# A change to a kernel

A Trainium2 kernel in Tile. Each change is traced through the code before it is run; then its result is given, and at the end why.

## The inputs

From the reference program:

~~~python
D_MODEL = 2048
BATCH = 1
SEQ = 256
DEPTH = 1
N_META = 16
BLOCK = 128
PAD = BLOCK - N_META
MIX_W = D_MODEL
GROUP_W = MIX_W // 4
SSM_W = GROUP_W
SSM_H = 16
SSM_G = SSM_W // SSM_H
SSM_P = 64
ML_HEADS = 4
ML_DH = GROUP_W // ML_HEADS
ML_CONV = 4
FX_HEADS = 4
FX_DH = GROUP_W // FX_HEADS
POOL_WINDOWS = (2, 4, 8, 16)
POOL_GW = GROUP_W // len(POOL_WINDOWS)
D_FF = 4 * D_MODEL
EPS = 1e-6
NEG = -1e30
IN_SPLIT = (SSM_W, GROUP_W, GROUP_W, GROUP_W, GROUP_W, ML_HEADS, ML_HEADS, GROUP_W, GROUP_W, GROUP_W, FX_HEADS, GROUP_W)
IN_COLS = sum(IN_SPLIT)
F32 = jnp.float32
_first_inputs = first_inputs
_narrow_inputs = first_inputs
DEPTH_2 = 2
MLA_HEADS = 8
MLA_NOPE_DIM = 128
MLA_ROPE_DIM = 64
MLA_V_DIM = 128
Q_LORA_RANK = 512
KV_LORA_RANK = 256
MLA_WIDTH = MLA_HEADS * MLA_V_DIM
RET_HEADS = 8
RET_QK_DIM = 128
RET_V_DIM = 128
RET_WIDTH = RET_HEADS * RET_V_DIM
RET_CHUNK = 128
MIX_WIDTH = MLA_WIDTH + RET_WIDTH
D_FF_2 = 4 * D_MODEL
Q_BLOCK = 128
def setup_inputs(seed=0):
    out = dict(first_inputs(seed))
    for name, value in second_inputs(seed + 1).items():
        if name != "x":
            out[name + "_2"] = value
    return out
def setup_inputs(seed=0):
    import zlib
    import numpy as np
    out = dict(_drawn_inputs(seed))
    spreads = {}
    factors = {'attn_norm_2': 8.0,
     'q_norm_2': 8.0,
     'kv_norm_2': 8.0,
     'w_uq_2': 4.157,
     'beta_attn_2': 64.0,
     'beta_ret_2': 8.0,
     'mlp_norm_2': 8.0,
     'final_norm_2': 7.726}
    for name, (base, spread) in spreads.items():
        noise = np.random.default_rng([zlib.crc32(name.encode()), seed]).standard_normal(out[name].shape)
        drawn = base * np.exp(spread * noise) if base else spread * noise
        out[name] = __import__('jax').numpy.asarray(drawn.astype(out[name].dtype))
    for name, factor in factors.items():
        out[name] = (out[name] * factor).astype(out[name].dtype)
    return out
~~~

## The kernel

This version passes the check below. Parts that the changes do not touch are left out, as marked.

~~~python
import math
import numpy as np
import concourse.bacc as bacc
import concourse.bass as bass
import concourse.tile as tile
from concourse import mybir
from concourse.bass_utils import run_bass_kernel_spmd
F32 = mybir.dt.float32
F32R = mybir.dt.float32r
I32 = mybir.dt.int32
AF = mybir.ActivationFunctionType
ALU = mybir.AluOpType
PSUM = bass.MemoryType.PSUM
P = 128
D = 2048
NK = D // P
T = 256
META = 16
L = T + META
# ... lines 20 to 23 left out
RB = ((0, META), (META, META + P), (META + P, L))
VEC = {}
_off = 0
for _n, _w in (
    ("g_pre_mix", 16), ("g_pre_ffn", 16), ("attn_norm0", 16), ("attn_norm1", 16),
# ... lines 29 to 31 left out
    ("lam_re", 16), ("lam_im", 16), ("log_dt", 16), ("gate_b", 1),
):
    VEC[_n] = (_off, _off + _w)
    _off += _w
NVEC = _off
CST = {}
# ... lines 38 to 44 stand in the diff
NCST = _off
class Kern:
    def __init__(self, tc, io):
        self.tc, self.nc, self.io = tc, tc.nc, io
        self.n = 0
    def nm(self, s):
        self.n += 1
        return f"{s}_{self.n}"
    def g(self, w=L, dt=F32):
        return self.gp.tile([P, w], dt, tag="g", name=self.nm("g"))
    def z2(self):
        return self.zp.tile([P, 512], F32, tag="z2", name=self.nm("z"), bufs=3)
    def mixed(self, k):
        self.mix[k] = self.g(T, F32R), self.g(T, F32R)
        return self.mix[k]
# ... lines 60 to 69 stand in the diff
    def cst(self, name, p0=0, p1=P):
        a, b = CST[name]
        return self.csts[p0:p1, a:b]
    def queue(self, aps):
        r = range(len(self.wlist), len(self.wlist) + len(aps))
        self.wlist.extend(aps)
        return list(r)
    def prefetch(self, i):
        nc = self.nc
        while self.wprep < len(self.wlist) and self.wprep <= i:
            j = self.wprep
            with self.tc.high_priority(self.boost):
                raw = self.wp.tile([P, 2048], F32, tag="wraw", name=f"wr{j}", bufs=self.rawbufs)
                nc.sync.dma_start(raw, self.wlist[j])
                hi = self.wp.tile([P, 2048], F32R, tag="whi", name=f"wh{j}", bufs=self.wbufs)
                lo = self.wp.tile([P, 2048], F32R, tag="wlo", name=f"wl{j}", bufs=self.wbufs)
                nc.scalar.copy(hi, raw)
                nc.vector.tensor_tensor(lo, raw, hi.bitcast(F32), op=ALU.subtract)
# ... lines 88 to 92 left out
    def split(self, hi, lo, src, scale=None, scale_is_vec=False):
        nc = self.nc
        if scale is None:
            nc.scalar.copy(hi, src)
            nc.vector.tensor_tensor(lo, src, hi.bitcast(F32), op=ALU.subtract)
        else:
            nc.scalar.activation(hi, src, AF.Copy, scale=scale)
            nc.vector.scalar_tensor_tensor(lo, src, scale, hi.bitcast(F32), op0=ALU.mult, op1=ALU.subtract)
    def dense_t(self, out, w, cols, xh, xl, kts):
        mm = self.nc.tensor.matmul
        hi, lo = w
        for j, k in enumerate(kts):
# ... lines 105 to 108 left out
    def dense_n(self, outs, w, xh, xl, ks, first, last, nt=512, c0=0, cs=512):
        mm = self.nc.tensor.matmul
        hi, lo = w
        for j, k in enumerate(ks):
            c = c0 + j * cs
            for tb, o in enumerate(outs):
# ... lines 115 to 137 left out
    def bcast_cols(self, out, cols):
        nc = self.nc
        pst = self.ps(out.shape[1])
        for col, rows, a, b in cols:
            dg = self.g(P)
            nc.vector.tensor_scalar(dg[:rows, :rows], self.cst("ident", 0, rows)[:, :rows], col, None, op0=ALU.mult)
            nc.tensor.matmul(pst[:, a:b], self.ones[:rows, :P], dg[:rows, :rows], start=True, stop=True)
# ... lines 145 to 151 stand in the diff
        self.vecs = self.cp.tile([P, NVEC], F32, name="vecs")
        self.ones = self.cp.tile([P, P], F32, name="ones")
        self.halfpi = self.cp.tile([P, 1], F32, name="halfpi")
        self.xh = self.xp.tile([P, NK, L], F32R, name="xh")
        self.xl = self.xp.tile([P, NK, L], F32R, name="xl")
        nc.scalar.dma_start(self.vecs, self.io["vecs"])
        nc.vector.memset(self.ones, 1.0)
        nc.vector.memset(self.halfpi, math.pi / 2)
    def xhk(self, a=0, b=L):
# ... lines 161 to 163 left out
    def exp_parts(self, x, n):
        nc = self.nc
        tt, ts, stt = nc.vector.tensor_tensor, nc.vector.tensor_scalar, nc.vector.scalar_tensor_tensor
        xc, k, r, p, s = (self.sp.tile([P, n], F32, tag="exp%d" % i, name=self.nm("e"), bufs=2) for i in range(5))
        ts(xc, x, -87.0, 88.0, op0=ALU.max, op1=ALU.min)
        ts(k, xc, 1.4426950408889634, None, op0=ALU.mult)
        self.round_turns(k, k)
        stt(r, k, -0.693359375, xc, op0=ALU.mult, op1=ALU.add)
        stt(r, k, 2.12194440e-4, r, op0=ALU.mult, op1=ALU.add)
        ts(p, r, 1.0 / 5040, None, op0=ALU.mult)
        for c in (1.0 / 720, 1.0 / 120, 1.0 / 24, 1.0 / 6, 0.5, 1.0):
            stt(p, p, c, r, op0=ALU.add, op1=ALU.mult)
        ts(s.bitcast(I32), k, 127.0, 8388608.0, op0=ALU.add, op1=ALU.mult)
        return p, s
    def mod2pi(self, x, n, w=None):
        nc = self.nc
        c1 = 6.28125
        c2 = float(np.float32(math.floor((2 * math.pi - c1) * 2 ** 21) / 2 ** 21))
        c3 = 2 * math.pi - c1 - c2
        k = self.sp.tile([P, n], F32, tag="mk%d" % n, name=self.nm("k"), bufs=1)
        nc.vector.tensor_scalar(k, x, 1.0 / (2 * math.pi), None, op0=ALU.mult)
        self.round_turns(k, k)
        for c in (c1, c2, c3):
            nc.vector.scalar_tensor_tensor(x, k, -c, x, op0=ALU.mult, op1=ALU.add)
        nc.vector.tensor_scalar(x, x, 3.1415925, -3.1415925, op0=ALU.min, op1=ALU.max)
    def ssm_scalars(self):
        nc = self.nc
        tt, ts, stt = nc.vector.tensor_tensor, nc.vector.tensor_scalar, nc.vector.scalar_tensor_tensor
        sp = self.sp
        def s():
            self.n += 1
            return sp.tile([P, 16], F32, name=self.nm("sc"), tag=self.nm("sc"), bufs=1)
# ... lines 196 to 198 left out
        stt(dt, p, 1.0, e, op0=ALU.add, op1=ALU.mult)
        x = s()
        tt(x, lre, dt, op=ALU.mult)
        p, e = self.exp_parts(x, 16)
        r, em1 = s(), s()
        stt(r, p, 1.0, e, op0=ALU.add, op1=ALU.mult)
        tt(em1, p, e, op=ALU.mult)
        stt(em1, e, -1.0, em1, op0=ALU.add, op1=ALU.add)
        th = s()
        tt(th, lim, dt, op=ALU.mult)
        self.mod2pi(th, 16)
        ab, sn, cs, hs = s(), s(), s(), s()
        nc.scalar.activation(ab, th, AF.Abs)
        nc.scalar.activation(sn, th, AF.Sin)
        nc.scalar.activation(cs, ab, AF.Sin, bias=self.halfpi, scale=-1.0)
        nc.scalar.activation(hs, th, AF.Sin, scale=0.5)
        f, f16, k = s(), s(), s()
        ts(f, th, 1.0 / (2 * math.pi), None, op0=ALU.mult)
        ts(f16, f, 16.0, None, op0=ALU.mult)
        self.round_turns(k, f16)
        tt(f16, f16, k, op=ALU.subtract)
        nre, nim = s(), s()
        tt(nre, em1, cs, op=ALU.mult)
        tt(hs, hs, hs, op=ALU.mult)
        stt(nre, hs, -2.0, nre, op0=ALU.mult, op1=ALU.add)
        tt(nim, r, sn, op=ALU.mult)
        den, a, b = s(), s(), s()
        tt(den, lre, lre, op=ALU.mult)
        tt(a, lim, lim, op=ALU.mult)
        tt(den, den, a, op=ALU.add)
        nc.vector.reciprocal(den, den)
        cre, cim = s(), s()
        tt(a, nre, lre, op=ALU.mult)
        tt(b, nim, lim, op=ALU.mult)
        tt(a, a, b, op=ALU.add)
        tt(cre, a, den, op=ALU.mult)
        tt(a, nim, lre, op=ALU.mult)
        tt(b, nre, lim, op=ALU.mult)
        tt(a, a, b, op=ALU.subtract)
        tt(cim, a, den, op=ALU.mult)
        self.r, self.f, self.f16 = r, f, f16
        ct = self.gp.tile([P, 2, 16, 32], F32, name="ct", tag="b4", bufs=self.b4)
        nc.scalar.dma_start(ct, self.io["ssm_c"])
        self.cpr = self.gp.tile([P, 16, 32], F32, name="cpr", bufs=1)
        self.cpi = self.gp.tile([P, 16, 32], F32, name="cpi", bufs=1)
        tmp = self.gp.tile([P, 16, 32], F32, name="ctmp", tag="b4", bufs=self.b4)
        br = cre[:, :, None].to_broadcast([P, 16, 32])
        bi = cim[:, :, None].to_broadcast([P, 16, 32])
        tt(self.cpr, ct[:, 0], br, op=ALU.mult)
        tt(tmp, ct[:, 1], bi, op=ALU.mult)
        tt(self.cpr, self.cpr, tmp, op=ALU.subtract)
        tt(self.cpi, ct[:, 0], bi, op=ALU.mult)
        tt(tmp, ct[:, 1], br, op=ALU.mult)
# ... lines 252 to 301 stand in the diff
        nc.vector.scalar_tensor_tensor(y, u[:, META:], self.vec("ssm_d", c), yps[:, :T], op0=ALU.mult, op1=ALU.add)
        nc.scalar.activation(q, y, AF.Square)
        nc.vector.tensor_scalar(q, q, 0.044715, 1.0, op0=ALU.mult, op1=ALU.add)
        nc.vector.tensor_tensor(q, q, y, op=ALU.mult)
        nc.scalar.activation(q, q, AF.Tanh, scale=math.sqrt(2 / math.pi))
        nc.vector.scalar_tensor_tensor(y, q, 1.0, y, op0=ALU.add, op1=ALU.mult)
        self.split(yh, yl, y, scale=0.5)
    def glu(self, chunk, half, yh, yl):
        nc = self.nc
        w = self.weight(chunk)
        for j in range(2):
            n = 2 * half + j
            pv, pg = self.dps()[:, :T], self.dps()[:, :T]
            self.dense_t(pv, w, lambda k: (2 * j * 4 + k) * P, lambda k: yh[k], lambda k: yl[k], range(4))
            self.dense_t(pg, w, lambda k: ((2 * j + 1) * 4 + k) * P, lambda k: yh[k], lambda k: yl[k], range(4))
            v, t = self.g(T), self.g(T)
            nc.scalar.activation(v, pv, AF.Identity, bias=self.hglub[:, n:n + 1], scale=0.5)
            nc.scalar.activation(t, pg, AF.Tanh, bias=self.hglub[:, 4 + n:5 + n], scale=0.5)
            nc.vector.scalar_tensor_tensor(v, t, 1.0, v, op0=ALU.add, op1=ALU.mult)
            self.split(*self.mixed(n), v)
    def gates(self, p, rsb):
        nc = self.nc
        tt, ts, stt = nc.vector.tensor_tensor, nc.vector.tensor_scalar, nc.vector.scalar_tensor_tensor
        f, e, cum = self.g(), self.g(), self.g()
        tt(f, p, rsb, op=ALU.mult)
        ts(f, f, self.vec("gate_b"), None, op0=ALU.add)
        nc.scalar.activation(e, f, AF.Abs)
        nc.scalar.activation(e, e, AF.Exp, scale=-1.0)
        nc.scalar.activation(e, e, AF.Ln, bias=1.0)
        stt(e, f, 0.0, e, op0=ALU.min, op1=ALU.subtract)
        nc.vector.tensor_tensor_scan(cum, self.ones[:, 0:1].to_broadcast([P, L]), e, 0.0, op0=ALU.mult, op1=ALU.add)
        cm, at = self.g()[:4], self.g()[:4]
        self.ncf = self.g()[:4]
        self.negm = self.g()[:4]
        nc.scalar.copy(cm, cum[32:36])
        nc.scalar.mul(self.ncf, cum[64:68], -1.0)
        tt(at, f[0:4], cm, op=ALU.subtract)
        nc.vector.tensor_tensor_scan(self.negm, at, at, 0.0, op0=ALU.max, op1=ALU.max)
        ts(self.negm, self.negm, -1.0, None, op0=ALU.mult)
        tt(cm, self.negm, cm, op=ALU.subtract)
        nc.scalar.activation(cm, cm, AF.Exp)
        pa = self.ps(20)
        id4 = self.cst("ident", 0, 4)[:, :4]
        for j, (a, b) in enumerate(RB):
# ... lines 346 to 349 left out
        nc.scalar.copy(self.am[:META, 0], pa[:META, 0:4])
        nc.scalar.copy(self.am[:, 1:3], pa[:, 4:12].rearrange("p (j h) -> p j h", j=2))
        self.expm = self.small([P, 2, 4], tag="gexpm", bufs=1)
        nc.scalar.copy(self.expm, pa[:, 12:20].rearrange("p (j h) -> p j h", j=2))
    def conv_silu(self, raw, tile_i, n0):
        nc = self.nc
        w = L - n0
        c, th = self.g(w), self.g(w)
        nc.scalar.activation(c, raw[:, 3 + n0:3 + L], AF.Copy, scale=self.vec("conv", 4 * tile_i + 3))
# ... lines 359 to 361 left out
        nc.scalar.activation(th, c, AF.Tanh, scale=0.5)
        nc.vector.scalar_tensor_tensor(c, th, 1.0, c, op0=ALU.add, op1=ALU.mult)
        return c
    def v_nat(self, ps, aug):
        nc = self.nc
        vt = self.g()
        nc.scalar.copy(vt, ps)
        pv = self.ps(3 * P)
        for j, (a, b) in enumerate(RB):
            nc.tensor.transpose(pv[:b - a, j * P:j * P + P], vt[:, a:b], self.cst("ident"))
        v = self.gp.tile([P, 3, P + 1], F32, tag="vn", name=self.nm("vn"), bufs=2)
        for j, (a, b) in enumerate(RB):
            n = b - a
            nc.scalar.activation(v[:n, j, :P], pv[:n, j * P:j * P + P], AF.Copy, scale=self.rs1[:n, j:j + 1])
# ... lines 376 to 378 left out
    def mlstm_head(self, h, q, k, v):
        nc = self.nc
        mm, stt = nc.tensor.matmul, nc.vector.scalar_tensor_tensor
        cs = 0.25 * P ** -0.5
        mask = self.cst("mask_st")
        bc = self.ps(T)
        mm(bc, self.cst("sel", 0, 4)[:, h * P:h * P + P], self.negm[:, META:], start=True, stop=True)
        s0 = self.ps(512)
        mm(s0[:META, :T], k[:, 0:META], q, start=True, stop=True)
        mm(s0[:, T:], k[:, META:META + P], q, start=True, stop=True)
        s1 = self.ps(P)
        mm(s1, k[:, META + P:L], q[:, P:], start=True, stop=True)
        ea, eb, ec = self.g(T), self.g(T), self.g(P)
        nc.scalar.activation(ea[:META], bc[:META], AF.Exp, bias=self.am[:META, 0, h:h + 1])
        stt(eb, bc, self.am[:, 1, h:h + 1], mask, op0=ALU.add, op1=ALU.add)
        nc.scalar.activation(eb, eb, AF.Exp)
        stt(ec, bc[:, P:], self.am[:, 2, h:h + 1], mask[:, :P], op0=ALU.add, op1=ALU.add)
        nc.scalar.activation(ec, ec, AF.Exp)
        stt(ea[:META], s0[:META, :T], cs, ea[:META], op0=ALU.mult, op1=ALU.mult)
        stt(eb, s0[:, T:], cs, eb, op0=ALU.mult, op1=ALU.mult)
        stt(ec, s1, cs, ec, op0=ALU.mult, op1=ALU.mult)
        num = self.ps(2 * (P + 1))
        for j in range(2):
            o = num[:, j * (P + 1):(j + 1) * (P + 1)]
            t = slice(j * P, j * P + P)
            mm(o, ea[:META, t], v[:META, 0], start=True, stop=False)
# ... lines 405 to 408 left out
        nc.scalar.copy(ns, num.rearrange("p (j c) -> p j c", j=2))
        for j in range(2):
            junk = self.g(P)
            nc.scalar.activation(junk, ns[:, j, :P], AF.Square, accum_out=self.mlss[:, j, h:h + 1])
            nc.vector.tensor_copy(self.mlden[:, j, h:h + 1], ns[:, j, P:P + 1])
        return ns
    def mlstm_finish(self, nums, so):
        nc = self.nc
        tt, ts = nc.vector.tensor_tensor, nc.vector.tensor_scalar
# ... lines 418 to 421 left out
        tt(r, r, em, op=ALU.max)
        nc.vector.reciprocal(r, r)
        tt(rr, r, r, op=ALU.mult)
        tt(rr, rr, ss, op=ALU.mult)
        y = self.rms(rr, 8, P)
        sc = self.small([P, 8])
        tt(sc, r, y, op=ALU.mult)
        for h in range(4):
            pt = self.ps(T)
            for j in range(2):
                hs = self.g(P)
                ts(hs, nums[h][:, j, :P], sc[:, 4 * j + h:4 * j + h + 1], None, op0=ALU.mult)
                nc.tensor.transpose(pt[:, j * P:j * P + P], hs, self.cst("ident"))
            x = self.g(T)
            nc.vector.scalar_tensor_tensor(x, so[h], 1.0, pt, op0=ALU.add, op1=ALU.mult)
            self.split(*self.mixed(4 + h), x, scale=self.hmlg[:, h:h + 1])
    def softmax_rows(self, s, ns, mask, scale, normalize):
# ... lines 439 to 442 left out
        nc.vector.tensor_scalar(mx, mx, -scale, None, op0=ALU.mult)
        nc.scalar.activation(p, p, AF.Exp, bias=mx, scale=scale, accum_out=sm)
# ... lines 445 to 448 left out
    def fox_head(self, h, q, k, v):
        nc = self.nc
        mm = nc.tensor.matmul
        id_ = self.cst("ident")
        ps = []
        for j in range(2):
            ns = META + P * (j + 1)
            s = self.ps(ns)
            mm(s, self.cst("sel", 0, 4)[:, h * P:h * P + P], self.ncf[:, :ns], start=True, stop=False)
            mm(s, q[:, j * P:j * P + P], k[:, :ns], start=False, stop=True)
            p, _ = self.softmax_rows(s, ns, self.cst("mask_ts")[:, L - ns:], 1.0, True)
            ps.append(p)
        t0, t1 = self.ps(512), self.ps(P)
        for j in range(2):
            nc.tensor.transpose(t0[:META, j * P:j * P + P], ps[j][:, 0:META], id_)
            nc.tensor.transpose(t0[:, T + j * P:T + j * P + P], ps[j][:, META:META + P], id_)
        nc.tensor.transpose(t1, ps[1][:, META + P:], id_)
        pa, pb, pc = self.g(T), self.g(T), self.g(P)
        nc.scalar.copy(pa[:META], t0[:META, :T])
        nc.vector.tensor_copy(pb, t0[:, T:])
        nc.scalar.copy(pc, t1)
        o = self.ps(T)
        mm(o, v[:META, 0, :P], pa[:META], start=True, stop=False)
        mm(o, v[:, 1, :P], pb, start=False, stop=False)
        mm(o[:, P:], v[:, 2, :P], pc, start=False, stop=True)
        self.split(*self.mixed(8 + h), o)
    def pool(self, i, u, pw):
        nc = self.nc
        w = 2 << i
        s, off = u, 0
        st = 1
        while st < w:
            nx = self.g()
            lo = META - (w - 1) + (2 * st - 1)
            nc.vector.tensor_tensor(nx[:, lo:], s[:, lo:], s[:, lo - st:L - st], op=ALU.add)
            s, st = nx, 2 * st
        d = self.g(T)
        nc.vector.scalar_tensor_tensor(d, s[:, META:], 1.0 / w, u[:, META:], op0=ALU.mult, op1=ALU.subtract)
        p = self.ps(T)
        nc.tensor.matmul(p, pw[:, i], d, start=True, stop=True)
        self.split(*self.mixed(12 + i), p, scale=self.vec("pool_scale", i))
    def block1_mix(self):
        nc, io = self.nc, self.io
        tt, stt = nc.vector.tensor_tensor, nc.vector.scalar_tensor_tensor
        self.mix = [None] * NK
        order = PROJ1[:4] + ["gate"] + PROJ1[4:]
        wi = {n: io["w_in"][i] for i, n in enumerate(PROJ1 + ["gate"])}
        chunk = dict(zip(order[:33], self.queue([wi[n] for n in order[:33]])))
        glu_c = self.queue([io["glu_w"][i] for i in range(2)])
        chunk.update(zip(order[33:], self.queue([wi[n] for n in order[33:]])))
        wo_c = self.queue([io["w_out"][cg, kg] for cg in range(4) for kg in self.wo_order])
        xts = []
        def load_x(c):
            xt = self.gp.tile([P, 2, L], F32, tag="b4", name=self.nm("xt"), bufs=self.b4)
            nc.sync.dma_start(xt, io["x_t"][:, 2 * c:2 * c + 2])
            xts.append(xt)
# ... lines 505 to 507 left out
            load_x(c)
        self.prefetch(1)
        for c in range(8):
            if c >= 4:
                load_x(c)
            for k in range(2):
# ... lines 514 to 520 stand in the diff
        for z in range(2):
            c = slice(1024 * z, 1024 * z + 1024)
            xt = self.gp.tile([P, 1024], F32, tag="b4", name=self.nm("xn"), bufs=self.b4)
            nc.scalar.dma_start(xt[:META], io["meta"][:, c])
# ... lines 525 to 531 stand in the diff
        self.rs1 = self.small([P, 3], tag="rs1", bufs=1)
        nc.vector.tensor_copy(self.rs1, rs)
        rsb = self.gp.tile([P, L], F32, name="rsb", bufs=1)
        self.bcast_cols(rsb, [(self.rs1[:b - a, j:j + 1], b - a, a, b) for j, (a, b) in enumerate(RB)])
        self.hglub = self.small([P, 8], tag="hglub", bufs=1)
        nc.vector.tensor_scalar(self.hglub, self.vec("glu_b", 0, 8), 0.5, None, op0=ALU.mult)
        self.hmlg = self.small([P, 4], tag="hmlg", bufs=1)
        nc.vector.tensor_scalar(self.hmlg, self.vec("ml_g", 0, 4), 0.5, None, op0=ALU.mult)
        self.mlss = self.small([P, 2, 4], tag="mlss", bufs=1)
        self.mlden = self.small([P, 2, 4], tag="mlden", bufs=1)
        def proj(name, a=0):
            p = self.dps()[:, :L - a]
            w = self.weight(chunk[name])
            xh, xl = self.xhk(a)
            self.dense_t(p, w, lambda k: k * P, xh, xl, range(NK))
            return p
        def evac(name, a=0, pad=0, scale=None):
            p = proj(name, a)
            if pad:
                t = self.gp.tile([P, 3 + L], F32, tag="cv", name=self.nm("cv"), bufs=3)
                nc.vector.memset(t[:, 0:3], 0.0)
# ... lines 553 to 574 stand in the diff
            q = self.conv_silu(evac(f"mq{h}", pad=3), h, META)
            k = self.conv_silu(evac(f"mk{h}", pad=3), 4 + h, 0)
            v = self.v_nat(proj(f"mv{h}"), True)
            o = evac(f"mo{h}", META)
            nc.scalar.activation(o, o, AF.Tanh, scale=0.5)
            so.append(o)
            nums.append(self.mlstm_head(h, q, k, v))
            ssm_group(h)
        self.mlstm_finish(nums, so)
        for h in range(4):
            q = evac(f"fq{h}", META, scale=P ** -0.5)
            k = evac(f"fk{h}")
            v = self.v_nat(proj(f"fv{h}"), False)
            self.fox_head(h, q, k, v)
# ... lines 589 to 594 stand in the diff
            self.pool(i, evac("pu%d" % i), pw)
        return wo_c
    def mixk(self):
        m = list(self.mix)
        return lambda k: m[k][0], lambda k: m[k][1]
    def to_x(self, cg, gain):
        nc = self.nc
        for k in range(4 * cg, 4 * cg + 4):
            pt = self.ps(T)
            for tb in range(2):
                nc.tensor.transpose(pt[:, tb * P:tb * P + P], self.X[:, tb, k * P:k * P + P], self.cst("ident"))
            self.split(self.xh[:, k, :T], self.xl[:, k, :T], pt, scale=self.vec(gain, k))
    def x_ssq(self, cg, ssq):
        nc = self.nc
        for tb in range(2):
            nc.scalar.activation(self.z2(), self.X[:, tb, 512 * cg:512 * cg + 512], AF.Square,
                                 accum_out=ssq[:, tb, cg:cg + 1])
    def rms_parts(self, ssq):
        s = self.small([P, 2])
        self.nc.vector.tensor_reduce(s, ssq, axis=mybir.AxisListType.X, op=ALU.add)
# ... lines 615 to 617 left out
    def post_norm(self, y, ssq_y, gain):
# ... lines 619 to 621 left out
        for cg in range(4):
            c = slice(512 * cg, 512 * cg + 512)
            for tb in range(2):
                x = self.X[:, tb, c]
# ... lines 626 to 629 left out
    def take(self, cg, src, y, ssq, gi):
        nc = self.nc
        gb = self.z2()
        nc.scalar.dma_start(gb, self.io["g_post"][:, gi, 512 * cg:512 * cg + 512])
        for tb in range(2):
            nc.scalar.activation(self.z2(), src[tb], AF.Square, accum_out=ssq[:, tb, cg:cg + 1])
            nc.vector.tensor_tensor(y(tb, cg), src[tb], gb, op=ALU.mult)
    def ffn(self, up, down, rs, done):
        nc = self.nc
        xh, xl = self.xhk(0, T)
        hht = self.yp.tile([P, NK, T], F32R, name=self.nm("hh"), tag="hh", bufs=1)
        hlt = self.yp.tile([P, NK, T], F32R, name=self.nm("hl"), tag="hl", bufs=1)
        hh, hl = (lambda k: hht[:, k]), (lambda k: hlt[:, k])
        for qt in range(4):
            for c in range(4):
# ... lines 645 to 648 left out
                us = []
                for tb in range(2):
                    u = self.yp.tile([P, 512], F32, tag="u", name=self.nm("u"), bufs=4)
                    nc.vector.tensor_scalar(u, outs[tb], 0.0, rs[:, tb:tb + 1], op0=ALU.max, op1=ALU.mult)
                    nc.scalar.activation(u, u, AF.Square)
                    us.append(u)
                for k in range(4):
                    pt = self.ps(T)
                    for tb in range(2):
                        nc.tensor.transpose(pt[:, tb * P:tb * P + P], us[tb][:, k * P:k * P + P], self.cst("ident"))
# ... lines 659 to 671 left out
    def out_dense(self, chunks, order, cg, xh, xl):
        outs = [self.dps(), self.dps()]
        for j, kg in enumerate(order):
# ... lines 675 to 677 left out
    def block1_out(self, wo_c):
        yt = [self.gp.tile([P, 2, 512], F32, tag="b4", name=self.nm("y"), bufs=self.b4) for _ in range(4)]
        y = lambda tb, cg: yt[cg][:, tb]
        ssq = self.new_ssq()
        hh, hl = self.mixk()
        for cg in range(4):
            self.take(cg, self.out_dense(wo_c, self.wo_order, cg, hh, hl), y, ssq, 0)
        return self.post_norm(y, ssq, "g_pre_ffn")
    def block1_ffn(self, rs):
        nc, io = self.nc, self.io
        up, down = self.queue_ffn(io["mlp_w1"], io["mlp_w2"])
        yt = self.yp.tile([P, 2, D], F32, name="y", tag="y", bufs=1)
        y = lambda tb, cg: yt[:, tb, 512 * cg:512 * cg + 512]
        ssq = self.new_ssq()
        def done(cg, qt, outs):
            for tb in range(2):
                if qt == 0:
                    nc.scalar.copy(y(tb, cg), outs[tb])
                else:
                    nc.vector.tensor_tensor(y(tb, cg), outs[tb], y(tb, cg), op=ALU.add)
            if qt == 3:
                self.take(cg, [y(tb, cg) for tb in range(2)], y, ssq, 1)
        self.ffn(up, down, rs, done)
        return self.post_norm(y, ssq, "attn_norm0")
    def rope_tables(self):
        nc = self.nc
        pos_i = self.yp.tile([P, T], I32, name="posi", tag="u", bufs=4)
        pos = self.yp.tile([P, T], F32, name="posf", tag="u", bufs=4)
        nc.scalar.dma_start(pos_i, self.io["positions"])
        nc.vector.tensor_copy(pos, pos_i)
        self.rope = {}
        for dim in (128, 64):
            a = self.yp.tile([P, T], F32, name=f"ang{dim}", tag="u", bufs=4)
            b = self.yp.tile([P, T], F32, name=f"anb{dim}", tag="u", bufs=4)
            cs = self.rp.tile([P, T], F32, name=f"cos{dim}")
            sn = self.rp.tile([P, T], F32, name=f"sin{dim}")
            nc.vector.tensor_scalar(a, pos, self.cst(f"inv{dim}"), None, op0=ALU.mult)
            self.mod2pi(a, T)
            nc.scalar.activation(b, a, AF.Abs)
            nc.scalar.activation(sn, a, AF.Sin)
            nc.scalar.activation(cs, b, AF.Sin, bias=self.halfpi, scale=-1.0)
            self.rope[dim] = (cs, sn)
    def rotate(self, a, b, cs, sn, oa=None, ob=None):
        tt = self.nc.vector.tensor_tensor
        t1, t2 = self.g(T), self.g(T)
        oa = self.g(T) if oa is None else oa
        ob = self.g(T) if ob is None else ob
        tt(oa, a, cs, op=ALU.mult)
        tt(t1, b, sn, op=ALU.mult)
        tt(ob, b, cs, op=ALU.mult)
        tt(t2, a, sn, op=ALU.mult)
        tt(oa, oa, t1, op=ALU.subtract)
        tt(ob, ob, t2, op=ALU.add)
# ... lines 731 to 749 left out
        tt = nc.vector.tensor_tensor
        tt(v, pn, rs, op=ALU.mult)
        tt(v, v, rs, op=ALU.mult)
        y = self.rms(v, 2, n * P)
        rt = self.small([P, 2])
        tt(rt, y, rs, op=ALU.mult)
# ... lines 756 to 758 left out
    def attn_layer(self, l, rs):
        nc, io = self.nc, self.io
        tt, ts, stt, mm = nc.vector.tensor_tensor, nc.vector.tensor_scalar, nc.vector.scalar_tensor_tensor, nc.tensor.matmul
        gp = self.gp
# ... lines 763 to 783 left out
        def b4():
            return gp.tile([P, 2, 512], F32, tag="b4", name=self.nm("b4"), bufs=self.b4)
        rsb = self.g(T)
# ... lines 787 to 801 left out
        p1, p2 = self.ps(T), self.ps(T)
        ksel = self.cst("ksel")
# ... lines 804 to 827 left out
        scale = 192 ** -0.5
# ... lines 829 to 897 left out
        def ret_head(h, vr, on, mv):
# ... lines 899 to 907 left out
            pt = gp.tile([P, 384], F32, tag="pt", name=self.nm("pt"), bufs=3)
            tt(pt, s, dec, op=ALU.mult)
            o = self.ps(T)
            hv = slice(P * (h % 4), P * (h % 4) + P)
# ... lines 912 to 914 left out
            for tb in range(2):
# ... lines 916 to 919 left out
                nc.scalar.copy(on[:, tb, hv], ob)
        for c in range(2):
            vr = b4()
# ... lines 923 to 925 left out
            for tb in range(2):
                nc.scalar.activation(vr[:, tb], outs[tb], AF.Copy, scale=rs[:, tb:tb + 1])
            if c == 0:
                mla_out()
            on = b4()
# ... lines 931 to 934 left out
            ts(var, mv[:, :, 1], EPS, None, op0=ALU.add)
            rstd = self.rsqrt(var, 8)
            sg = b4()
# ... lines 938 to 940 left out
            for tb in range(2):
                z = self.z2()
                nc.scalar.activation(z, outs[tb], AF.Copy, scale=rs[:, tb:tb + 1])
                nc.scalar.activation(sg[:, tb], z, AF.Tanh, scale=0.5)
                stt(sg[:, tb], sg[:, tb], 1.0, z, op0=ALU.add, op1=ALU.mult)
            for j in range(4):
                hv = slice(P * j, P * j + P)
                for tb in range(2):
                    i = 2 * j + tb
                    ts(on[:, tb, hv], on[:, tb, hv], mv[:, i, 0:1], rstd[:, i:i + 1], op0=ALU.subtract, op1=ALU.mult)
            for j in range(4):
                hv = slice(P * j, P * j + P)
                h = 4 * c + j
                pt = self.ps(T)
# ... lines 955 to 957 left out
                self.split(*self.mixed(8 + h), pt, scale=hb[:, h:h + 1])
        return cwo
    def x_add(self, cg, outs):
        for tb in range(2):
            x = self.X[:, tb, 512 * cg:512 * cg + 512]
            self.nc.vector.tensor_tensor(x, outs[tb], x, op=ALU.add)
    def attn_out(self, l, cwo):
        hh, hl = self.mixk()
        ssq = self.new_ssq()
        for cg in range(4):
            self.x_add(cg, self.out_dense(cwo, self.o_order, cg, hh, hl))
            self.to_x(cg, f"mlp_norm{l}")
            self.x_ssq(cg, ssq)
        return self.rms_parts(ssq)
    def layer_ffn(self, l, rs, next_gain):
        up, down = self.queue_ffn(self.io["w_up"][l], self.io["w_down"][l])
        ssq = self.new_ssq()
        def done(cg, qt, outs):
            self.x_add(cg, outs)
            if qt == 3:
                if next_gain:
                    self.to_x(cg, next_gain)
                self.x_ssq(cg, ssq)
        self.ffn(up, down, rs, done)
        return self.rms_parts(ssq)
    def run(self):
# ... lines 984 to 1013 stand in the diff
                for cg in range(4):
                    for tb in range(2):
                        c = slice(512 * cg, 512 * cg + 512)
                        o = fp.tile([P, 512], F32, tag="o", name=self.nm("o"), bufs=4)
                        nc.vector.scalar_tensor_tensor(o, self.X[:, tb, c], self.rsk[:, tb:tb + 1], gf[:, c],
# ... lines 1019 to 1025 stand in the diff
    PROJ1 += [f"{_n}{_h}" for _n in ("mq", "mk", "mv", "mo")]
for _h in range(4):
    PROJ1 += [f"{_n}{_h}" for _n in ("fq", "fk", "fv")]
PROJ1 += ["pu%d" % i for i in range(4)]
def cols_t(v):
    return np.asarray(v).reshape(-1, P).T
# ... lines 1032 to 1037 left out
def constants():
    c = np.zeros((P, NCST), np.float32)
    def put(name, v):
        a, b = CST[name]
        c[:v.shape[0], a:b] = v
    i = np.arange(P)
    put("ident", np.eye(P))
    put("tri", (i[:, None] <= i[None, :]).astype(np.float32))
    put("mask_st", np.concatenate([np.where(i[:, None] <= i[None, :], 0.0, NEG), np.zeros((P, P))], 1))
    put("mask_ts", np.concatenate([np.zeros((P, L - P)), np.where(i[None, :] <= i[:, None], 0.0, NEG)], 1))
    sel = np.zeros((4, 4, P))
# ... lines 1049 to 1057 stand in the diff
    ks = np.zeros((P, 2, P))
    for z in range(2):
        for m in range(P):
            ks[32 * z + m % 32, z, m] = 1.0
    put("ksel", ks.reshape(P, 2 * P))
    return c
def decay_table():
    d = np.zeros((P, 8, 384), np.float64)
    i = np.arange(P)
# ... lines 1067 to 1074 left out
def prepare(inp):
# ... lines 1076 to 1079 left out
    a["x_t"] = h.reshape(L, NK, P).transpose(2, 1, 0)
    a["x_n"] = x.reshape(2, P, D).transpose(1, 0, 2)
    a["meta"] = meta
    vecs = np.zeros((P, NVEC), np.float32)
    def put(name, v):
        s, e = VEC[name]
        vecs[:, s:e] = v
    put("g_pre_mix", cols_t(f["g_pre_mix"][0]))
    put("g_pre_ffn", cols_t(f["g_pre_ffn"][0]))
    for l in range(2):
        put(f"attn_norm{l}", cols_t(f["attn_norm_2"][l]))
        put(f"mlp_norm{l}", cols_t(f["mlp_norm_2"][l]))
        put(f"beta_attn{l}", cols_t(f["beta_attn_2"][l]))
        put(f"beta_ret{l}", cols_t(f["beta_ret_2"][l]))
        put(f"q_norm{l}", cols_t(f["q_norm_2"][l]))
        put(f"kv_norm{l}", cols_t(f["kv_norm_2"][l]))
    put("conv", f["ml_conv_w"][0].reshape(4, 8, P).transpose(2, 1, 0).reshape(P, 32))
    put("ml_g", cols_t(f["ml_norm_g"][0]))
    put("pool_scale", cols_t(f["pool_scale"][0]))
    put("ssm_d", cols_t(f["ssm_d"][0].reshape(-1)))
    put("glu_b", cols_t(f["ssm_glu_b"][0]))
    put("lam_re", cols_t(f["ssm_lam_re"][0].reshape(-1)))
    put("lam_im", cols_t(f["ssm_lam_im"][0].reshape(-1)))
    put("log_dt", cols_t(np.repeat(f["ssm_log_dt"][0], 64)))
    gb = np.zeros((P, 1), np.float32)
    gb[0:4, 0], gb[32:36, 0], gb[64:68, 0] = f["ml_gate_bias"][0][:4], f["ml_gate_bias"][0][4:], f["fx_gate_bias"][0]
    put("gate_b", gb)
# ... lines 1107 to 1111 left out
    names = ("su", "mq", "mk", "mv", "mo", "mi", "mf", "fq", "fk", "fv", "ff", "pu")
    offs = dict(zip(names, np.cumsum((0,) + sizes)))
    cols = np.concatenate([np.arange(P) + offs[n[:2]] + P * int(n[2:]) for n in PROJ1])
# ... lines 1115 to 1120 left out
    for z, (bn, cn) in enumerate((("ssm_b_re", "ssm_c_re"), ("ssm_b_im", "ssm_c_im"))):
# ... lines 1122 to 1134 left out
    a["g_post"] = np.broadcast_to(np.stack([f["g_post_mix"][0], f["g_post_ffn"][0]]), (P, 2, D))
    a["positions"] = np.broadcast_to(f["positions_2"].reshape(1, T), (P, T)).astype(np.int32, copy=False)
# ... lines 1137 to 1174 left out
def build(nc, arrays):
    io = {}
    for name, v in arrays.items():
        io[name] = nc.dram_tensor(f"in_{name}", v.shape, mybir.dt.from_np(v.dtype), kind="ExternalInput").ap()
    io["out"] = nc.dram_tensor("out", (T, D), F32, kind="ExternalOutput").ap()
# ... lines 1180 to 1187 left out
~~~

## The check

Each version is built for the chip and then run in the instruction-level simulator with its race detector on. The run must end, and the outputs must be finite and agree with the reference within bounds. A version can fail by a data race, a semaphore race, a deadlock, NaN or inf, wrong values, a read of memory that it has not written, or a refusal by the build. The simulator fills memory that was never written with NaN and refuses most reads of bytes that still belong to an earlier tile. Tile gives a tile its slot at its first write; tiles of one tag take their slots in the order in which the code first writes them, while other ready work may be reordered; a deadlock over slots is found when the kernel is built.

## Change 1, to the kernel above

~~~diff
--- before.py
+++ after.py
@@ -38,7 +38,7 @@
 _off = 0
 for _n, _w in (
     ("ident", 128), ("tri", 128), ("mask_st", 256), ("mask_ts", 272), ("sel", 512),
-    ("t1", 272), ("t0", 272), ("inv128", 1), ("inv64", 1), ("ksel", 256),
+    ("t1", 256), ("t0", 256), ("tm", 16), ("inv128", 1), ("inv64", 1), ("ksel", 256),
 ):
     CST[_n] = (_off, _off + _w)
     _off += _w
@@ -60,10 +60,10 @@
     def small(self, shape, dt=F32, tag=None, bufs=None):
         return self.sp.tile(shape, dt, tag=tag or "s%d" % int(np.prod(shape[1:])), name=self.nm("s"), bufs=bufs)
     def ps(self, w=512, parts=P):
-        t = self.pp.tile([P, 512], F32, tag="m", name=self.nm("pm"), bufs=4)
+        t = self.pp.tile([P, 512], F32, tag="m", name=self.nm("pm"), bufs=self.banks[1])
         return t[:parts, :w]
     def dps(self):
-        return self.pp.tile([P, 512], F32, tag="d", name=self.nm("pd"), bufs=4)
+        return self.pp.tile([P, 512], F32, tag="d", name=self.nm("pd"), bufs=self.banks[0])
     def vec(self, name, i=0, n=1):
         a, b = VEC[name]
         return self.vecs[:, a + i:a + i + n]
@@ -145,7 +145,7 @@
         nc.scalar.copy(out, pst)
     def setup(self, ctx_pools):
         nc = self.nc
-        self.cp, self.wp, self.xp, self.pp, self.sp = ctx_pools
+        self.cp, self.wp, self.xp, self.sp = ctx_pools
         self.wlist, self.wprep, self.wt = [], 0, {}
         self.look, self.rawbufs, self.wbufs = 2, 3, 2
         self.csts = self.cp.tile([P, NCST], F32, name="csts")
@@ -252,50 +252,77 @@
         stt(self.cpi, self.cpi, -1.0, tmp, op0=ALU.mult, op1=ALU.subtract)
         self.bre = self.gp.tile([P, 2, 4, P], F32, name="bbd", tag="b4", bufs=self.b4)
         nc.scalar.dma_start(self.bre, self.io["ssm_b"])
-    def ssm_table(self, i):
-        nc = self.nc
-        a, b, c = self.g(), self.g(), self.g()
-        ts, stt, tt = nc.vector.tensor_scalar, nc.vector.scalar_tensor_tensor, nc.vector.tensor_tensor
-        ts(a, self.cst("t1"), self.f16[:, i:i + 1], None, op0=ALU.mult)
-        stt(a, self.cst("t0"), self.f[:, i:i + 1], a, op0=ALU.mult, op1=ALU.add)
+    def turns_sin(self, a, b, cos, sin, nsin=None):
+        nc = self.nc
         self.round_turns(b, a)
-        tt(a, a, b, op=ALU.subtract)
+        nc.vector.tensor_tensor(a, a, b, op=ALU.subtract)
+        nc.scalar.activation(sin, a, AF.Sin, scale=6.283185)
+        if nsin is not None:
+            nc.scalar.activation(nsin, a, AF.Sin, scale=-6.283185)
         nc.scalar.activation(b, a, AF.Abs)
-        nc.scalar.activation(c, a, AF.Sin, scale=6.283185)
-        nc.scalar.activation(a, b, AF.Sin, bias=self.halfpi, scale=-6.283185)
-        return a, c
-    def ssm_state(self, i, u, yps, tab):
+        nc.scalar.activation(cos, b, AF.Sin, bias=self.halfpi, scale=-6.283185)
+    def s1(self):
+        return self.gp.tile([P, T], F32, tag="s1", name=self.nm("s1"), bufs=6)
+    def ssm_meta(self, us):
         nc = self.nc
         tt = nc.vector.tensor_tensor
-        cs, sn = tab
+        sh = [P, 16, META]
+        v3 = lambda t: t.rearrange("p (i t) -> p i t", i=16)
+        a, b, cs, sn = self.s1(), self.s1(), self.s1(), self.s1()
+        tt(v3(a), self.f[:, :, None].to_broadcast(sh), self.cst("tm")[:, None, :].to_broadcast(sh), op=ALU.mult)
+        self.turns_sin(a, b, cs, sn)
+        ub = self.gp.tile([P, 4, 4, META], F32, name="ub", bufs=1)
+        nc.vector.memset(ub, 0.0)
+        bm = self.pp.tile([P, 2, T], F32, tag="b", name="bm", bufs=1)
+        for c in range(4):
+            for j in range(4):
+                rows = slice(32 * j, 32 * j + 32)
+                nc.scalar.copy(ub[rows, c, j], us[c][rows, :META])
+            for z in range(2):
+                nc.tensor.matmul(bm[:, z, 64 * c:64 * c + 64], self.bre[:, z, c],
+                                 ub[:, c].rearrange("p j t -> p (j t)"), start=True, stop=True)
+        x, y, zr, zi = self.s1(), self.s1(), a, b
+        tt(x, bm[:, 0], cs, op=ALU.mult)
+        tt(y, bm[:, 1], sn, op=ALU.mult)
+        tt(zr, x, y, op=ALU.add)
+        tt(x, bm[:, 1], cs, op=ALU.mult)
+        tt(y, bm[:, 0], sn, op=ALU.mult)
+        tt(zi, x, y, op=ALU.subtract)
+        rm = cs
+        nc.vector.tensor_copy(v3(rm), self.r[:, :, None].to_broadcast(sh))
+        nc.vector.memset(v3(rm)[:, :, 0:1], 0.0)
+        self.q0 = self.gp.tile([P, 2, T], F32, name="q0", bufs=1)
+        for z, v in enumerate((zr, zi)):
+            nc.vector.tensor_tensor_scan(self.q0[:, z], rm, v, 0.0, op0=ALU.mult, op1=ALU.add)
+    def ssm_state(self, i, u, yps):
+        nc = self.nc
+        tt = nc.vector.tensor_tensor
+        scr = self.X.rearrange("p a (s z t) -> p (a s) z t", z=2, t=T)
+        k = i % 2
+        A, B, C, sn = (scr[:, 4 * k + n] for n in range(4))
+        a, b, cs = self.s1(), self.s1(), self.s1()
+        nc.scalar.activation(b, self.cst("t1"), AF.Copy, scale=self.f16[:, i:i + 1])
+        nc.vector.scalar_tensor_tensor(a, self.cst("t0"), self.f[:, i:i + 1], b, op0=ALU.mult, op1=ALU.add)
+        self.turns_sin(a, b, cs, sn[:, 0], sn[:, 1])
+        cb = cs[:, None, :].to_broadcast([P, 2, T])
         j, c = i % 4, i // 4
         rows = slice(32 * j, 32 * j + 32)
-        bu = []
+        bu = self.pp.tile([P, 2, T], F32, tag="b", name=self.nm("bu"), bufs=1)
         for z in range(2):
-            p = self.ps(L)
-            nc.tensor.matmul(p, self.bre[rows, z, c], u[rows], start=True, stop=True)
-            bu.append(p)
-        a, b, zr, zi = self.g(), self.g(), self.g(), self.g()
-        tt(a, bu[0], cs, op=ALU.mult)
-        tt(b, bu[1], sn, op=ALU.mult)
-        tt(zr, a, b, op=ALU.add)
-        c2, d = self.g(), self.g()
-        tt(c2, bu[1], cs, op=ALU.mult)
-        tt(d, bu[0], sn, op=ALU.mult)
-        tt(zi, c2, d, op=ALU.subtract)
-        rb = self.r[:, i:i + 1].to_broadcast([P, L])
-        nc.vector.tensor_tensor_scan(a, rb, zr, 0.0, op0=ALU.mult, op1=ALU.add)
-        nc.vector.tensor_tensor_scan(b, rb, zi, 0.0, op0=ALU.mult, op1=ALU.add)
-        R = slice(META, L)
-        tt(zr[:, R], a[:, R], cs[:, R], op=ALU.mult)
-        tt(c2[:, R], b[:, R], sn[:, R], op=ALU.mult)
-        tt(zr[:, R], zr[:, R], c2[:, R], op=ALU.subtract)
-        tt(zi[:, R], a[:, R], sn[:, R], op=ALU.mult)
-        tt(d[:, R], b[:, R], cs[:, R], op=ALU.mult)
-        tt(zi[:, R], zi[:, R], d[:, R], op=ALU.add)
+            nc.tensor.matmul(bu[:, z], self.bre[rows, z, c], u[rows, META:], start=True, stop=True)
+        tt(A, bu, cb, op=ALU.mult)
+        tt(B, bu[:, ::-1], sn, op=ALU.mult)
+        tt(A, A, B, op=ALU.add)
+        rb = self.r[:, i:i + 1].to_broadcast([P, T])
+        for z in range(2):
+            q0 = self.q0[:, z, META * i + META - 1:META * i + META]
+            nc.vector.tensor_tensor_scan(B[:, z], rb, A[:, z], q0, op0=ALU.mult, op1=ALU.add)
+        tt(A, B, cb, op=ALU.mult)
+        tt(C, B[:, ::-1], sn, op=ALU.mult)
+        tt(A, A, C, op=ALU.subtract)
         o = yps[rows, :T]
-        nc.tensor.matmul(o, self.cpr[:, i], zr[:, R], start=True, stop=False)
-        nc.tensor.matmul(o, self.cpi[:, i], zi[:, R], start=False, stop=True)
+        nc.tensor.matmul(o, self.cpr[:, i], A[:, 0], start=True, stop=False)
+        nc.tensor.matmul(o, self.cpi[:, i], A[:, 1], start=False, stop=True)
     def ssm_out(self, c, u, yps, yh, yl):
         nc = self.nc
         y, q = self.g(T), self.g(T)
@@ -514,7 +541,6 @@
                 kk = 2 * c + k
                 self.split(self.xh[:, kk], self.xl[:, kk], xts[c][:, k], scale=self.vec("g_pre_mix", kk))
         self.prefetch(2)
-        nc.scalar.dma_start(self.X, io["x_n"])
         nc.scalar.dma_start(self.csts, io["csts"])
         ss2 = self.small([P, 3, 2], tag="ss2", bufs=1)
         nc.vector.memset(ss2, 1.0)
@@ -525,7 +551,8 @@
             nc.scalar.activation(xt[:META], xt[:META], AF.Square, accum_out=ss2[:META, 0, z:z + 1])
             for j in range(2):
                 xt = self.gp.tile([P, 1024], F32, tag="b4", name=self.nm("xn"), bufs=self.b4)
-                nc.scalar.activation(xt, self.X[:, j, c], AF.Square, accum_out=ss2[:, j + 1, z:z + 1])
+                nc.scalar.dma_start(xt, io["x_n"][:, j, c])
+                nc.scalar.activation(xt, xt, AF.Square, accum_out=ss2[:, j + 1, z:z + 1])
         ss = self.small([P, 3], tag="ss1", bufs=1)
         tt(ss, ss2[:, :, 0], ss2[:, :, 1], op=ALU.add)
         rs = self.rms(ss, 3, D)
@@ -553,22 +580,23 @@
                 o = t[:, 3:]
             else:
                 t = o = self.g(L - a)
-            if scale:
-                stt(o, p, scale, rsb[:, a:], op0=ALU.mult, op1=ALU.mult)
-            else:
-                tt(o, p, rsb[:, a:], op=ALU.mult)
+            with self.tc.high_priority(self.boost):
+                if scale:
+                    stt(o, p, scale, rsb[:, a:], op0=ALU.mult, op1=ALU.mult)
+                else:
+                    tt(o, p, rsb[:, a:], op=ALU.mult)
             return t
         self.ssm_scalars()
         us = []
         for c in range(4):
             us.append(evac("su%d" % c))
+        self.ssm_meta(us)
         self.gates(proj("gate"), rsb)
         yh, yl = ([self.g(T, F32R) for c in range(4)] for z in range(2))
         def ssm_group(c):
-            yps = self.pp.tile([P, 512], F32, tag="m", name=self.nm("yps"), bufs=4)
-            tabs = [self.ssm_table(4 * c + j) for j in range(4)]
+            yps = self.pp.tile([P, 512], F32, tag="y", name=self.nm("yps"), bufs=1)
             for j in range(4):
-                self.ssm_state(4 * c + j, us[c], yps, tabs[j])
+                self.ssm_state(4 * c + j, us[c], yps)
             self.ssm_out(c, us[c], yps, yh[c], yl[c])
         nums, so = [], []
         for h in range(4):
@@ -589,6 +617,7 @@
         pwt = self.z2()
         pw = pwt.rearrange("p (i d) -> p i d", i=4)
         nc.scalar.dma_start(pwt, io["pool_w"])
+        nc.sync.dma_start(self.X, io["x_n"])
         for half in range(2):
             self.glu(glu_c[half], half, yh, yl)
         for i in range(4):
@@ -984,30 +1013,35 @@
         tc, nc, io = self.tc, self.nc, self.io
         self.wo_order = (1, 2, 0, 3)
         self.o_order = (0, 1, 2, 3)
+        psum = lambda n: tc.tile_pool(name=n, bufs=1, space=PSUM, reuse_waits="tile")
         with tc.tile_pool(name="cp", bufs=1) as cp, tc.tile_pool(name="wp", bufs=1) as wp, \
                 tc.tile_pool(name="xp", bufs=1) as xp, tc.tile_pool(name="sp", bufs=4) as sp, \
-                tc.tile_pool(name="rp", bufs=1) as rp, tc.tile_pool(name="pp", bufs=1, space=PSUM) as pp:
-            self.setup((cp, wp, xp, pp, sp))
+                tc.tile_pool(name="rp", bufs=1) as rp:
+            self.setup((cp, wp, xp, sp))
             self.rp = rp
             self.X = rp.tile([P, 2, D], F32, name="X")
             self.rsk = rp.tile([P, 2], F32, name="rsk")
             with tc.tile_pool(name="g1", bufs=self.g1bufs, reuse_waits="tile") as gp:
                 self.gp = self.zp = gp
                 self.b4 = 5
-                wo_c = self.block1_mix()
-                nc.vector.tensor_copy(self.rsk, self.block1_out(wo_c))
-            with tc.tile_pool(name="y1", bufs=1, reuse_waits="tile") as yp:
-                self.yp = self.zp = yp
-                self.rope_tables()
-                nc.vector.tensor_copy(self.rsk, self.block1_ffn(self.rsk))
-            for l in range(2):
-                with tc.tile_pool(name=f"g2{l}", bufs=self.g2bufs, reuse_waits="tile") as gp:
-                    self.gp = self.zp = gp
-                    self.b4 = 6
-                    nc.vector.tensor_copy(self.rsk, self.attn_out(l, self.attn_layer(l, self.rsk)))
-                with tc.tile_pool(name=f"y2{l}", bufs=1, reuse_waits="tile") as yp:
+                self.banks = (3, 3)
+                with psum("p1") as self.pp:
+                    wo_c = self.block1_mix()
+                    nc.vector.tensor_copy(self.rsk, self.block1_out(wo_c))
+            self.banks = (4, 4)
+            with psum("p2") as self.pp:
+                with tc.tile_pool(name="y1", bufs=1, reuse_waits="tile") as yp:
                     self.yp = self.zp = yp
-                    nc.vector.tensor_copy(self.rsk, self.layer_ffn(l, self.rsk, "attn_norm1" if l == 0 else None))
+                    self.rope_tables()
+                    nc.vector.tensor_copy(self.rsk, self.block1_ffn(self.rsk))
+                for l in range(2):
+                    with tc.tile_pool(name=f"g2{l}", bufs=self.g2bufs, reuse_waits="tile") as gp:
+                        self.gp = self.zp = gp
+                        self.b4 = 6
+                        nc.vector.tensor_copy(self.rsk, self.attn_out(l, self.attn_layer(l, self.rsk)))
+                    with tc.tile_pool(name=f"y2{l}", bufs=1, reuse_waits="tile") as yp:
+                        self.yp = self.zp = yp
+                        nc.vector.tensor_copy(self.rsk, self.layer_ffn(l, self.rsk, "attn_norm1" if l == 0 else None))
             with tc.tile_pool(name="fin", bufs=1, reuse_waits="tile") as fp:
                 gf = fp.tile([P, D], F32, name="gf")
                 nc.scalar.dma_start(gf, io["g_final"])
@@ -1019,7 +1053,7 @@
                                                        op0=ALU.mult, op1=ALU.mult)
                         nc.sync.dma_start(io["out"][tb * P:tb * P + P, c], o)
     boost = 3000
-    g1bufs = 38
+    g1bufs = 31
     g2bufs = 41
 PROJ1 = ["su%d" % i for i in range(4)]
 for _h in range(4):
@@ -1049,9 +1083,10 @@
     for h in range(4):
         sel[h, h] = 1.0
     put("sel", sel.reshape(4, 512))
-    t = np.arange(L)
-    put("t1", np.broadcast_to(t // 16, (P, L)))
-    put("t0", np.broadcast_to(t % 16, (P, L)))
+    t = np.arange(T)
+    put("t1", np.broadcast_to(t // 16, (P, T)))
+    put("t0", np.broadcast_to(t % 16, (P, T)))
+    put("tm", np.broadcast_to(np.arange(META) - META, (P, META)))
     for dim in (128, 64):
         inv = np.power(np.float32(10000.0), -np.arange(0, dim, 2, dtype=np.float32) / np.float32(dim))
         put(f"inv{dim}", np.tile(inv, 256 // dim)[:, None])
~~~

### Trace

1. The hunks in order.
- CST: `t1` and `t0` go from 272 to 256 columns; `tm`, 16 columns, is new.
- `ps`/`dps`: the bufs of PSUM tags "m" and "d" become `self.banks[1]` and `self.banks[0]`.
- `setup`: `pp` leaves the unpacked pools.
- SSM: `ssm_table` becomes `turns_sin`; `s1` (tag "s1", 6 slots of 1 KiB), `ssm_meta` (`ub`, `bm`, `q0`) and a new `ssm_state` using `self.X` as scratch are added.
- `block1_mix`: the early load of X is removed, the x_n squares load into "b4" tiles, evac arithmetic is boosted, `ssm_meta(us)` is called, `yps` moves to tag "y", and X loads late on sync.
- `run`: PSUM pools p1 (banks 3,3) and p2 (4,4).
- `g1bufs` 38 to 31.
- `constants`: t1, t0 and tm are filled.

2. Constants. `t = np.arange(T)` fills 256 columns and `tm` holds -16..-1 over 16 columns; both match CST. In `prepare` nothing printed reads the old widths. Closed by `put("tm", ...)`.

3. PSUM budget. In p1: d 3, m 3, b 1, y 1, which is 8 tiles of 2 KiB, that is 8 banks. In p2: 4 + 4 = 8. p1 closes before p2 opens. `bm` and each `bu` are [P, 2, 256] fp32 = 2048 bytes, exactly one bank, sharing tag "b" in turn.

4. Is 3 enough for tag "m"? `mlstm_head` makes bc, s0, s1 and num. num takes bc's slot; bc's last reader is the `stt(ec, bc[:, P:], ...)`, which needs only `am` and mask, not num. `fox_head` has t0, t1, o: three, and its two s tiles end in `softmax_rows`. For tag "d", `glu` has pv and pg per trip, released by the two activations. Enough.

5. `ssm_meta` values. Column 64c + 16j + t of `bm` has only rows 32j..32j+31 nonzero, since `memset(ub, 0.0)` precedes the copies into `ub[rows, c, j]`. So a K=128 matmul equals the old K=32 one for i = 4c + j. Each `start=True` clears bits over the bank, but no group accumulates, and the Trainium skill's PSUM page says only bits are cleared, not data. Columns 64c..64c+63 for c = 0..3 fill 256. `rm` is zero at t = 0 of each block, so the scan restarts for each i; q0 for i is column 16i+15: i=0 gives 15, i=7 gives 127, i=15 gives 255. In bounds.

6. `s1` slots. `ssm_meta` takes a, b, cs, sn, x, y: six. zr and zi reuse a and b after `turns_sin` has finished with them, and rm reuses cs after its last product. `ssm_state` takes three per trip; the earlier ones end without needing it. No cycle.

7. `ssm_state` scratch. X is [P, 2, 2048]; 2048 = 4·2·256, so `(a s)` gives 8 blocks of [2, 256]. k = 0 uses blocks 0..3, k = 1 blocks 4..7. A, B, C and sn are each written before being read; `sn[:, 0]` and `sn[:, 1]` are both written by `turns_sin`.

8. Signs. With sn = (s, -s): A = (bu0·c + bu1·s, bu1·c - bu0·s), which equals the old zr and zi. After the scan, A - C = (B0·c - B1·s, B1·c + B0·s), again the old result. The phase origin moves to position 16 in both the forward and the back rotation, so it cancels, and `tm` uses the same origin. Each product takes at most one PSUM input, which the PSUM page requires. `::-1` is a step along the free dimension, not partitions.

9. X lifetime. No read of X's x_n data remains before `nc.sync.dma_start(self.X, io["x_n"])`; the squares read their own "b4" tiles. The DMA stands after the loop with `ssm_group(h)`, and the tracked access history orders it behind the scratch readers. Its data is first needed in `post_norm`.

10. Evac boost. Only priority changes; a tag's first writes keep code order.

11. Is 31 enough for tag "g"? `g` takes the pool's default, `bufs=self.g1bufs`, so 31 slots. `mixed(k)` does `self.g(T, F32R), self.g(T, F32R)`: two slots of tag "g". Calls: `mixed(4 + h)` for h = 0..3, `mixed(8 + h)` for 0..3, `mixed(n)` with n = 2·half + j = 0..3, and `mixed(12 + i)` for i = 0..3. That is 16 calls, 32 tiles of one tag.

12. Can any mix tile be released before the last is written? `block1_out` reads them through `mixk` in `out_dense(wo_c, self.wo_order, cg, hh, hl)` for cg = 0..3, kg order (1, 2, 0, 3). The inner lines of `out_dense` are left out, but w_out chunks are queued as `[cg, kg]` for every cg and every kg, so each cg consumes all 16 k blocks. A tile such as `mix[4]` is therefore held until cg = 3 has read it.

13. Could cg = 3 read `mix[4]` early by reordering? Each cg takes two "d" tiles; there are 3 slots and first writes keep order. cg 3's tiles are the seventh and eighth, and need cg 0's two outputs drained by `take`. Those outputs are complete only after kg 3, which reads `mix[12..15]`. So cg 3 waits on `mix[15]`.

14. Last trip of `pool`, i = 3. Mixes 0..14 hold 30 slots, leaving one. `evac("pu3")` takes u; with w = 16 the loop's first `nx` needs a second slot while u is still read by it and later by `d`. No slot is free: 30 + u = 31, all held. Even without these temporaries the thirty-second mix tile has no slot. The old 38 left 8 beyond the 30; pool 3 needs u, s and nx at once, so 33 in all.

15. Can the held slots free otherwise? The 30 mix tiles wait for `block1_out`, which waits for `mix[15]`; u waits for `nx`. The cycle is closed on every schedule.

16. SBUF space: s1 6144 + q0 2048 + ub 1024 - 7·1088 - 64 = +1536 bytes. The total cannot be formed from the printed lines, and the growth is small.

17. Weighing. The arithmetic, scratch view and bank count hold. The one fault is slot demand on "g" in the g1 pool: at least 33 live tiles against 31 slots, independent of schedule, with the holders waiting on the tile that cannot start. The forecast is a deadlock over slots, found when the kernel is built.

Verdict before the run: it deadlocks (chance of passing: 4 in 100).

### Result

The version deadlocked.

~~~text
DeadlockException: Deadlock detected!
Tile g_489_3670 (needed by I-3671, InstTensorTensor from kernel.py::510) is waiting for a slot of tag 'g' of pool 'g1' (bufs=31); all of that tag's slots are held by g_314_2312, g_315_2313, g_320_2325, g_321_2326, g_326_2338, g_327_2339, g_332_2351, g_333_2352, g_358_2575, g_359_2576, g_384_2799, g_385_2800, g_410_3023, g_411_3024, g_436_3247, g_437_3248, g_443_3291, g_444_3292, g_449_3326, g_450_3327, g_455_3367, g_456_3368, g_461_3402, g_462_3403, g_468_3469, g_469_3470, g_476_3538, g_477_3539, g_485_3609, g_486_3610, g_488_3668.
Tile wh44_3785 (needed by I-3787, InstTensorCopy from kernel.py::86) is waiting for a slot of tag 'whi' of pool 'wp' (bufs=2); all of that tag's slots are held by wh42_3725, wh43_3755.
Tile pd_508_3822 (needed by I-3832, InstMatmult from kernel.py::118) is waiting for a slot of tag 'd' of pool 'p1' (bufs=3); all of that tag's slots are held by pd_502_3691, pd_503_3692, pd_507_3821.
Tile wr47_3883 (needed by I-3884, InstDMACopy from kernel.py::83) is waiting for a slot of tag 'wraw' of pool 'wp' (bufs=3); all of that tag's slots are held by wr44_3783, wr45_3823, wr46_3853.
If the tiles on a line above must be live at the same time, raise bufs= for their tag or give some of them another tag.
  line 1220, in kernel: build(nc, arrays)
  line 1215, in build: with tile.TileContext(nc) as tc:
~~~

## Trying a fix

Steps 11 to 15 found it: the 31 names listed for pool g1 are 30 mix tiles plus u, g_488_3668, and g_489_3670 is the first `nx` of pool 3. The repair must take mix tiles off tag "g"; tag "s1" stands idle by then.

~~~diff
--- before.py
+++ after.py
@@ -262,6 +262,6 @@
         nc.scalar.activation(b, a, AF.Abs)
         nc.scalar.activation(cos, b, AF.Sin, bias=self.halfpi, scale=-6.283185)
-    def s1(self):
-        return self.gp.tile([P, T], F32, tag="s1", name=self.nm("s1"), bufs=6)
+    def s1(self, dt=F32):
+        return self.gp.tile([P, T], dt, tag="s1", name=self.nm("s1"), bufs=6)
     def ssm_meta(self, us):
         nc = self.nc
@@ -514,5 +514,9 @@
         p = self.ps(T)
         nc.tensor.matmul(p, pw[:, i], d, start=True, stop=True)
-        self.split(*self.mixed(12 + i), p, scale=self.vec("pool_scale", i))
+        if i:
+            self.mix[12 + i] = self.s1(F32R), self.s1(F32R)
+        else:
+            self.mixed(12 + i)
+        self.split(*self.mix[12 + i], p, scale=self.vec("pool_scale", i))
     def block1_mix(self):
         nc, io = self.nc, self.io
~~~

Mixes 13 to 15 fill exactly the six "s1" slots, whose earlier tiles all end with the last `ssm_state`. Tag "g" then keeps 26 mixes, and pool 3 adds u, s and nx: 29 of 31. No slot or byte is added. The remaining risk is a fault that the deadlock hid, such as the scratch use of X. Chance of passing: 85 in 100.

The patched version passed the check.

The run confirms that the patch cures the fault and that the SBUF total fits; the patched version was not run on a chip. In the forecast, "26 mixes" should be 26 tiles, the pairs of mixes 0 to 12. Taking mix tiles off tag "g" was also not the only repair, as the forecast's "must" says: the message also names a larger bufs for the tag, and whether two more "g" slots would fit in SBUF was not tried. The change's `g1bufs = 31` stays. Given up is some freedom to overlap: the writes of mixes 13 to 15 wait for the last uses of the "s1" tiles before them.

## Why change 1 failed

The rule comes from the code and the message: tiles of one tag that live together need that many slots, and a tile that waits for a slot must not be one that the holders wait for. The earlier kernel had the same `pool` and `mixed` lines, and its `g1bufs = 38` covered the peak of 33 with five slots to spare.

On a chip. The build stops while the instructions are being ordered, so no program exists and nothing reaches a chip.

The trace in hindsight. Step 14 decided it, resting on the count in step 11, and both hold. Step 5 misnames the zero rows, which belong to the matching columns of `ub`, the moving operand, and not to `bm`, whose columns the matmul fills on all 128 partitions. Steps 12 and 13 rested partly on the left-out lines of `out_dense`; the three "d" slots shown held while a fourth tile waits agree with them. Step 16 left the space total open, and the pass of the patched version settles it, since the patch adds no slot. The patched version keeps the scan rewrite, the scratch view of `self.X` and the three-bank PSUM split as the change wrote them, so its pass supports the closures of steps 3 to 9.

To carry over. When a change lowers the slot count of a shared tag or adds live tiles to it, count at each point the long-lived tiles of that tag already written and the temporaries live with them, and compare the largest sum with the slot count.
